# A change to a kernel

A Trainium2 kernel in raw Bass. Each change is traced through the code before it is run; then its result is given, and at the end why.

## The inputs

From the reference program:

~~~python
D_MODEL = 1024
BATCH = 1
SEQ = 256
DEPTH = 2
DEC_BATCH = 8
DEC_SEQ = 8
PAST_LEN = 1024
PAGE_SIZE = 128
N_EVEN = (DEPTH + 1) // 2
N_ODD = DEPTH // 2
HEAD_DIM = 64
BLK = 128
RMS_EPS = 1e-6
NEG = -1e30
A_Q_HEADS = D_MODEL // 128
A_KV_HEADS = A_Q_HEADS // 4
A_GQA = A_Q_HEADS // A_KV_HEADS
A_WINDOW = 128
A_Q_W = A_Q_HEADS * HEAD_DIM
A_KV_W = A_KV_HEADS * HEAD_DIM
B_WIDTH = D_MODEL // 2
B_GROUP_CH = 16
B_GROUPS = B_WIDTH // B_GROUP_CH
B_STATE = 64
C_WIDTH = D_MODEL // 2
C_BLOCKS = 8
C_BLOCK_W = C_WIDTH // C_BLOCKS
C_CONV = 4
C_POWER = 8.0
D_PAIRS = ((128, 1), (512, 4), (2048, 16))
D_N_GROUPS = 3
D_HEADS_PER = 4
D_QKV_W = D_N_GROUPS * D_HEADS_PER * HEAD_DIM
D_OUT_W = D_HEADS_PER * HEAD_DIM
T5_BUCKETS = 32
T5_MAX_DIST = 2048
T5_HEADS = A_Q_HEADS + D_N_GROUPS * D_HEADS_PER
MOE_GROUPS = 4
MOE_PER_GROUP = 4
MOE_EXPERTS = MOE_GROUPS * MOE_PER_GROUP
MOE_TOPK = 2
MOE_FF = 256
EVEN_IN = A_Q_W + 2 * A_KV_W + B_WIDTH
EVEN_OUT = A_Q_W + B_WIDTH
~~~

The reference program's inputs, by name, type and shape:

~~~text
x_prompt: float32 [1, 256, 1024]
x_sample: float32 [8, 8, 1024]
cache_a_kv: float32 [1, 8, 128, 2, 2, 64]
state_b: float32 [1, 8, 32, 64, 2]
state_c_h: float32 [1, 8, 512]
state_c_conv: float32 [1, 8, 3, 512]
cache_d_g0: float32 [1, 8, 128, 2, 4, 64]
cache_d_g1: float32 [1, 8, 512, 2, 4, 64]
cache_d_g2: float32 [1, 8, 1024, 2, 4, 64]
rel_table: float32 [32, 20]
norm_mix: float32 [2, 1024]
norm_ffn: float32 [2, 1024]
norm_final: float32 [1024]
w_in_even: float32 [1, 1024, 1280]
w_out_even: float32 [1, 1024, 1024]
sinks_a: float32 [1, 8]
s5_a_re: float32 [1, 32, 64]
s5_a_im: float32 [1, 32, 64]
s5_log_dt: float32 [1, 32]
s5_b_re: float32 [1, 32, 64, 16]
s5_b_im: float32 [1, 32, 64, 16]
s5_c_re: float32 [1, 32, 16, 64]
s5_c_im: float32 [1, 32, 16, 64]
s5_d: float32 [1, 512]
s5_glu_w: float32 [1, 512, 512]
s5_glu_b: float32 [1, 512]
w_in_odd: float32 [1, 1024, 3328]
w_out_odd: float32 [1, 768, 1024]
conv_w: float32 [1, 4, 512]
conv_b: float32 [1, 512]
gate_a_w: float32 [1, 8, 64, 64]
gate_a_b: float32 [1, 512]
gate_x_w: float32 [1, 8, 64, 64]
gate_x_b: float32 [1, 512]
lru_lambda: float32 [1, 512]
moe_router_g: float32 [2, 1024, 4]
moe_router_g_b: float32 [2, 4]
moe_router_e: float32 [2, 1024, 16]
moe_router_e_b: float32 [2, 16]
moe_w_gate: float32 [2, 16, 1024, 256]
moe_w_up: float32 [2, 16, 1024, 256]
moe_w_down: float32 [2, 16, 256, 1024]
~~~

## The kernel

This version passes the check below. Parts that the changes do not touch are left out, as marked.

~~~python
import math
from contextlib import ExitStack
import numpy as np
import concourse.bass as bass
from concourse import mybir
F32 = mybir.dt.float32
I32 = mybir.dt.int32
U32 = mybir.dt.uint32
BF16 = mybir.dt.bfloat16
ALU = mybir.AluOpType
ACT = mybir.ActivationFunctionType
AX = mybir.AxisListType
P = 128
D = 1024
KC = D // P
SEQ, NB, NS = 256, 8, 8
TOK = SEQ + NB * NS
ROWS = (P, P, NB * NS)
# ... lines 19 to 22 left out
G, GC, NST, CH = 32, 16, 64, 8
# ... lines 24 to 30 left out
E_N, FF, CAP = 16, 256, 64
PAIR_N = E_N // 2
SLOT = 6144
RING, SLOTS = 3, 6
# ... lines 35 to 41 left out
def bias_of(table, heads, dist, far, dil):
    ok = (0 <= dist) & (dist <= far) & (dist % dil == 0)
# ... lines 44 to 47 left out
    def __init__(self, tensor, size, at=0):
        self.tensor, self.size, self.at = tensor, size, at
    def take(self, *shape):
        n = int(np.prod(shape))
        assert self.at + n <= self.size, (self.at, n, self.size)
        ap = self.tensor[:, self.at:self.at + n]
        self.at += n
        names = "abcdef"[:len(shape)]
        if len(shape) > 1:
            ap = ap.rearrange("p (" + " ".join(names) + ") -> p " + " ".join(names),
                              **{c: s for c, s in zip(names[1:], shape[1:])})
        return ap
class Link:
    def __init__(self, eng, sem):
        self.eng, self.sem, self.n = eng, sem, 0
    def __call__(self, ins):
        self.n += 1
        ins.then_inc(self.sem, 1)
        self.eng.wait_ge(self.sem, self.n)
class Core:
    def __init__(self, nc, ctx):
        self.nc, self.ctx = nc, ctx
        sb = lambda name, shape, dt=F32: ctx.enter_context(nc.sbuf_tensor(name, shape, dt))
        self.ring = sb("ring", [P, RING * SLOT])
        self.resid = sb("resid", [P, 3, D])
        self.xnT = sb("xnT", [P, KC, TOK])
        self.ident = sb("ident", [P, P])
        self.small = sb("small", [P, 40 + 4 * KC])
        self.cols = self.small[:, 0:40]
        self.gains = self.small[:, 40:].rearrange("p (l k) -> p l k", l=4)
        self.stat = sb("stat", [P, 16])
        self.AR = 28900
# ... lines 80 to 85 stand in the diff
        self.items, self.need, self.temp, self.cleared = None, None, [], []
    def set_items(self, items):
        self.items, self.need, self.need_dn = items, [], []
        landed, down = [0] * SLOTS, [0] * SLOTS
        for i, (at, _, _) in enumerate(items):
            landed[at] += 16
# ... lines 92 to 101 stand in the diff
        sp.dma_start(self.slot(i)[:, n:SLOT], src[:, n:SLOT]).then_inc(self.ring_dn[at], 16)
# ... lines 103 to 109 stand in the diff
    def sem(self, name):
        self.temp.append(self.nc.alloc_semaphore(name))
        return self.temp[-1]
    def keep_sem(self, name):
        return self.nc.alloc_semaphore(name)
    def recycle(self):
# ... lines 116 to 118 left out
        while nums:
            n = 1
            while n < len(nums) and nums[n] == nums[0] + n:
                n += 1
# ... lines 123 to 131 stand in the diff
            return self.ring[:, at * SLOT:at * SLOT + n]
        end = self.AR - (SLOTS - 1 - at) * SLOT
# ... lines 134 to 139 stand in the diff
def ring_items(x):
    items = [(0, KC * 768, x["w_qkv"]), (1, KC * 512, x["w_u"]), (2, 4 * 512, x["w_glu"]),
             (0, 4 * D, x["w_out_even"][0]), (1, 4 * D, x["w_out_even"][1])]
    items += [(MOE_SLOTS[0][e % 6], SLOT, x["w_moe"][0, e]) for e in range(E_N)]
    items += [(1, KC * 512, x["w_xr"]), (1, KC * 512, x["w_gate_c"]), (0, KC * 768, x["w_q"]), (2, KC * 768, x["w_k"]),
# ... lines 145 to 148 left out
IT_XR, IT_GATE, IT_Q, IT_K, IT_V, IT_OUT_O, IT_MOE1 = (IT_MOE0 + E_N + i for i in range(7))
# ... lines 150 to 158 left out
        for t, rows in enumerate(ROWS):
# ... lines 160 to 165 left out
        v, link = nc.vector, Link(dve, own)
# ... lines 167 to 170 left out
        for t, rows in enumerate(ROWS):
            v.tensor_scalar(xn[0:rows, t], c.resid[0:rows, t], c.stat[0:rows, 6 + t:7 + t], None,
                            ALU.mult).then_inc(xn_ok, 1)
        for t, rows in enumerate(ROWS):
# ... lines 175 to 182 left out
        for t, rows in enumerate(ROWS):
# ... lines 184 to 201 left out
def even_arena(c):
    t = {}
    ar = Carve(c.arena, c.AR)
    t["qT"], t["qS"], t["kT"], t["v"] = ar.take(4, SEQ), ar.take(NB, 32), ar.take(TOK), ar.take(3, P)
    t["uT"] = ar.take(4, TOK)
    late = ar.take(640)
# ... lines 208 to 224 left out
    at = ar.at
# ... lines 226 to 228 left out
    ar = Carve(c.arena, t_end(at), at)
# ... lines 230 to 246 left out
    zero = Carve(c.ring, SLOT, 4 * D)
# ... lines 248 to 251 left out
def copy_cache(eng, dst, src, w, row, copies):
# ... lines 253 to 256 left out
    eng.dma_start(dst[:, n * row:(w - NS) * row], old[:, (NS + n) * row:w * row]).then_inc(copies, 16)
def copy_d_cache(eng, x, n, copies):
    copy_cache(eng, x[f"o_d{n}_old"], x[f"cache_d_g{n}"], CACHE[n], 2 * D_H * HD, copies)
def even_mixer_block(c, x, ev, copies, zeroed):
# ... lines 261 to 283 left out
    yT, ygT, xn, bbar, bbd, oS, vs = (ev[n] for n in ("yT", "ygT", "xn", "bbar", "bbd", "oS", "vs"))
# ... lines 285 to 287 left out
    late = ev["late"]
# ... lines 289 to 295 left out
    bank = lambda name: c.bank[BANK_JOBS.index(name) % 8]
# ... lines 297 to 300 left out
    def filled(eng, name):
        eng.wait_ge(full, BANK_JOBS.index(name) + 1)
    def emptied(eng, name):
        if name in ACT_JOBS:
            eng.wait_ge(a_empty, ACT_JOBS.index(name) + 1)
        else:
            eng.wait_ge(d_empty, DVE_JOBS.index(name) + 1)
    group = lambda j, par: 2 * j + par
    with nc.Block(no_gpsimd_drain=True) as block:
        @block.sync
        def _(sp):
            sp.dma_start(ev["in"], x["even_in"]).then_inc(ld_in, 16)
            for t, src in enumerate((x["x_prompt"][0, 0:P, :], x["x_prompt"][0, P:SEQ, :],
                                     x["x_sample"].rearrange("b s d -> (b s) d"))):
                sp.dma_start(c.resid[0:ROWS[t], t, :], src).then_inc(ld_x[t], 16)
# ... lines 316 to 318 left out
            sp.dma_start(late, x["even_late"]).then_inc(ld_late, 16)
# ... lines 320 to 324 left out
            for s in range(CH):
                sp.dma_start(U[GC * (CH - 1 - s):GC * (CH - s)],
                             bass.AP(tensor=x["u_rows"].tensor, offset=s * NCH,
                                     ap=[[TOK, GC], [GC * TOK, G], [1, NCH]])).then_inc(u_in, 16)
# ... lines 329 to 348 left out
        def _(pool):
# ... lines 350 to 378 left out
            for n in range(3):
                src, dst = ((pa, pb), (sm[20], sm[21]), (sm[22], sm[23]))[n], ((sm[20], sm[21]), (sm[22], sm[23]),
# ... lines 381 to 405 left out
        def _(pe):
# ... lines 407 to 550 left out
            for half in range(2):
                claim(pe, f"oS{half}")
                rows = slice(32 * half, 32 * half + 32)
                for kv in range(2):
                    cols = slice(64 * kv, 64 * kv + 64)
# ... lines 556 to 583 left out
        def _(act):
# ... lines 585 to 651 left out
            exps("S", 4, lambda n: SS[:, n // 2, n % 2, :])
# ... lines 653 to 673 left out
            nc.scalar.copy(oaT[:, :, P:2 * P], bank("o1")[:, :].rearrange("p (i t) -> p i t", i=4)).then_inc(a_empty, 1)
        @block.vector
        def _(dve):
# ... lines 677 to 765 left out
            pk = [pw[:, r].unsqueeze(3).broadcast_to(shape) for r in range(2)]
# ... lines 767 to 771 left out
            v.tensor_tensor(cpv[0], cpv[0], tmp, ALU.subtract).then_inc(cp_ok, 1)
# ... lines 773 to 775 left out
            v.scalar_tensor_tensor(cpv[1], cpv[1], -1.0, tmp, ALU.mult, ALU.subtract).then_inc(cp_ok, 1)
# ... lines 777 to 805 left out
            def stats(k, S, m, nm, sk, sink):
# ... lines 807 to 809 left out
                v.tensor_tensor(sk, sink, m, ALU.subtract).then_inc(sm_arg[k], 1)
# ... lines 811 to 817 left out
            for kv in range(2):
                filled(dve, "sS" + "AB"[kv])
                v.scalar_tensor_tensor(SS[:, kv], bank("sS" + "AB"[kv])[:, 0:2 * SK].rearrange("p (h k) -> p h k", h=2),
                                       SCALE, bs[:, kv].unsqueeze(1).broadcast_to([P, 2, SK]), ALU.mult, ALU.add).then_inc(d_empty, 1)
# ... lines 822 to 832 left out
            def normalise(k, n, view, shape):
# ... lines 834 to 836 left out
                v.tensor_tensor(view, view, st[k][:, 3, 0:n].unsqueeze(2).broadcast_to(shape), ALU.mult).then_inc(p_ok[k], 1)
# ... lines 838 to 863 left out
    c.recycle()
PAIR_ROWS = 2 * TOK
SKIP = 1.0e6
# ... lines 867 to 872 stand in the diff
    k[:, P:2 * P] = np.arange(P)[:, None] < np.arange(P)[None, :]
    k[:, 2 * P:3 * P] = 1.0
    for t in range(3):
        k[:, 3 * P + t] = t * P + np.arange(P)
    return k
def moe_arena(c, layer):
    ar = Carve(c.arena, c.AR - 3 * SLOT)
    t = {"xn": ar.take(3, D)}
    at = ar.at
    t["route_in"] = ar.take(3 * P + 4 + KC * 20 + 20)
    k = t["route_in"][:, 0:3 * P + 4]
# ... lines 884 to 890 stand in the diff
    t["S"] = yo[:, 0:3 * E_N * CAP // 2].bitcast(BF16).rearrange("p (t e s) -> p t e s", t=3, e=E_N)
    t["sg"] = ar.take(2, FF)
    ar.at = 6464
    at = ar.at
    t["xgT"] = c.arena[:, at:at + 2 * D].rearrange("p (i k m) -> p i k m", i=2, k=KC)
    ar.at += 2 * D
    first = Carve(c.arena, at + 2 * D, at + D)
    t |= {"lg": first.take(3, 20), "R_room": first.take(3 * E_N * 2), "gmax": first.take(3, 8), "g8": first.take(3, 8),
          "gi": first.take(3, 8), "e8": first.take(3, 8), "emax": first.take(3, 8), "ei": first.take(3, 8), "gidx": first.take(3),
          "oh": first.take(3, 4), "pick": first.take(3, 4, 4), "sum_room": first.take(3 * E_N // 2), "tri_room": first.take(P),
          "off": first.take(2, PAIR_N), "pq": first.take(4, PAIR_N)}
# ... lines 902 to 913 stand in the diff
    nc = c.nc
    m = moe_arena(c, layer)
    s = lambda what: c.sem(f"m{layer}_{what}")
    ld = s("router_in")
    done, added, turned_pe, turned, lg_pe = s("pe_out"), s("added"), s("pe_t"), s("turned"), s("pe_logits")
    sq_ok, ms_ok, rstd_ok, xn_ok, rows_out = s("sq"), s("ms"), s("rstd"), s("xn"), s("rows_out")
# ... lines 920 to 928 stand in the diff
    iota, tri, ones = k[:, 0:P], m["tri"][:, 0:P], m["tri"][:, P:2 * P]
# ... lines 930 to 937 stand in the diff
    where = {}
    for item, k0, n in items:
        w = c.slot(item)[:, 0:n * D].rearrange("p (k n) -> p k n", k=n)
        for q in range(n):
            where[k0 + q] = w[:, q, :]
    def gathered(eng, j):
        i = (j - 1) % XG
        eng.wait_ge(c.xg_in[i], 16 * (layer * loads[i] + (j - 1) // XG + 1))
    def scattered(eng, i, n):
        eng.wait_ge(c.y_out[i], y_base[i] + 16 * n)
    with nc.Block(no_gpsimd_drain=True) as block:
        @block.sync
        def _(sp):
            for e in early:
                c.load_item(sp, item0 + e)
            for t, rows in enumerate(ROWS):
                sp.wait_ge(xn_ok, t + 1)
                sp.dma_start(x["x_rows"][t * P:t * P + rows, :], xn[0:rows, t]).then_inc(rows_out, 16)
                if t == 0:
                    sp.wait_ge(done, 6)
# ... lines 958 to 977 stand in the diff
            def gather(j):
                pool.indirect_dma_start(out=xn[:, (j - 1) % XG], out_offset=None, in_=x["x_rows"],
                                        in_offset=bass.IndirectOffsetOnAxis(ap=gather_idx[:, j:j + 1], axis=0),
                                        bounds_check=TOK - 1, oob_is_err=False).then_inc(c.xg_in[(j - 1) % XG], 16)
            def scatter(j):
                pool.wait_ge(yo_a, j + 1)
                pool.wait_ge(yo_b, j + 1)
                pool.indirect_dma_start(out=x["y_rows"], out_offset=bass.IndirectOffsetOnAxis(ap=scatter_idx[:, j:j + 1], axis=0),
                                        in_=yo[:, j % 2], in_offset=None, bounds_check=PAIR_ROWS - 1,
                                        oob_is_err=False).then_inc(c.y_out[j % 2], 16)
# ... lines 988 to 993 left out
            pool.wait_ge(zeroed, 16)
            for j in range(LAST):
# ... lines 996 to 1002 stand in the diff
                for q in range(n_parts):
                    last = nc.tensor.matmul(c.bank[2 * t + h][:, :], parts[q][:, t * P:(t + 1) * P],
# ... lines 1005 to 1033 left out
            def turn(j):
                gathered(pe, j)
                pe.wait_ge(xt_ok, 2 * j)
                for q in range(KC):
                    last = nc.tensor.transpose(c.bank[q // 4][:, (q % 4) * P:(q % 4 + 1) * P], xn[:, (j - 1) % XG, q * P:(q + 1) * P],
                                               c.ident[:, :])
                last.then_inc(xt_pe, 1)
            def up(j):
                w = [c.slot(item0 + 2 * j + i)[:, 0:KC * 2 * FF].rearrange("p (k n) -> p k n", k=KC) for i in range(2)]
                c.arrived(pe, item0 + 2 * j)
# ... lines 1044 to 1049 stand in the diff
                                                start=(q == 0), stop=(q == KC - 1))
                last.then_inc(up_pe, 1)
            def turn_hidden(j):
                pe.wait_ge(hid_ok, j + 1)
                if j >= 1:
                    pe.wait_ge(ht_ok, j)
                for f in range(2):
                    last = nc.tensor.transpose(c.bank[6][:, f * P:(f + 1) * P], hid[:, j % 2, f * P:(f + 1) * P], c.ident[:, :])
                last.then_inc(ht_pe, 1)
            def down(j):
# ... lines 1060 to 1062 left out
                pe.wait_ge(ht_ok, j + 1)
                if j >= 1:
                    pe.wait_ge(yo_a, j)
                    pe.wait_ge(yo_b, j)
                else:
                    pe.wait_ge(idx_ok, 1)
                for h in range(2):
                    for f in range(2):
                        for i in range(2):
                            half = slice(64 * i, 64 * i + 64)
# ... lines 1073 to 1105 stand in the diff
            project(0, 1)
            project(1, 0)
            turn_rows(0)
            project(1, 1)
            pe.wait_ge(ld, ROUTER_LOADS)
            logits(0)
            turn_rows(1)
# ... lines 1113 to 1121 stand in the diff
                for u in range(t + 1):
                    nc.tensor.matmul(c.bank[7][:, 16 * t:16 * t + 16], tri if u == t else ones, m["sum"][:, u, :],
                                     start=(u == 0), stop=(u == t))
# ... lines 1125 to 1130 stand in the diff
            pe.wait_ge(S_ok, 3)
            for j in range(PAIR_N):
                for t in range(3):
                    last = nc.tensor.matmul(c.bank[5][:, 8 * j:8 * j + 8],
                                            m["S"][:, t, 2 * j:2 * j + 2, :].rearrange("p e s -> p (e s)"),
                                            m["R"][:, t, 2 * j:2 * j + 2, :].rearrange("p e q -> p (e q)"),
                                            start=(t == 0), stop=(t == 2))
            last.then_inc(idx_pe, 1)
            gather_first(1)
            for j in range(PAIR_N):
# ... lines 1141 to 1153 stand in the diff
            for t, rows in enumerate(ROWS):
                act.wait_ge(added, 2 * t + 2)
                nc.scalar.activation(xn[0:rows, t], c.resid[0:rows, t], ACT.Square,
# ... lines 1157 to 1160 left out
                nc.scalar.activation(xn[0:rows, t], c.resid[0:rows, t], ACT.Copy, scale=c.stat[0:rows, 6 + t:7 + t]).then_inc(xn_ok, 1)
# ... lines 1162 to 1165 left out
            for j in range(PAIR_N):
                act.wait_ge(up_pe, j + 1)
                if j >= 2:
                    act.wait_ge(hid_ok, j - 1)
                nc.scalar.activation(sg[:, j % 2], c.bank[2 + j % 2][:, 0:FF], ACT.Silu).then_inc(sg_ok, 1)
                act.wait_ge(ht_pe, j + 1)
# ... lines 1172 to 1184 stand in the diff
            def add(t):
                for h in range(2):
                    dve.wait_ge(done, 2 * t + h + 1)
                    r = c.resid[0:ROWS[t], t, h * 512:(h + 1) * 512]
                    ps = c.bank[2 * t + h][0:ROWS[t], :] if t < 2 else c.bank[4][64 * h:64 * h + 64, :]
# ... lines 1190 to 1202 left out
            def first_turned(h):
                dve.wait_ge(first_pe, h + 1)
                v.tensor_tensor(xgT[:, 0, 4 * h:4 * h + 4, :], c.bank[h][:, :].rearrange("p (k r) -> p k r", k=4),
                                c.gains[:, gain, 4 * h:4 * h + 4].unsqueeze(2).broadcast_to([P, 4, P]), ALU.mult).then_inc(xt_ok, 1)
            def xg_turned(j):
                dve.wait_ge(xt_pe, j)
                if j >= 2:
                    dve.wait_ge(up_pe, j - 1)
# ... lines 1211 to 1234 left out
            for t, rows in enumerate(ROWS):
                ins = v.scalar_tensor_tensor(m["lg"][0:rows, t], c.bank[6][0:rows, 32 * t:32 * t + 20], c.stat[0:rows, 6 + t:7 + t],
# ... lines 1237 to 1239 left out
            for t in range(3):
                ins = v.max(m["gmax"][:, t], m["g8"][:, t])
            link(ins)
            for t in range(3):
                ins = v.max_index(m["gi"].bitcast(U32)[:, t], m["gmax"][:, t], m["g8"][:, t])
# ... lines 1245 to 1253 left out
            for t in range(3):
                ins = v.max(m["emax"][:, t], m["e8"][:, t])
            link(ins)
            for t in range(3):
                ins = v.max_index(m["ei"].bitcast(U32)[:, t], m["emax"][:, t], m["e8"][:, t])
            link(ins)
            for q in range(2):
                ins = v.tensor_copy(m["eid"][:, q], m["ei"].bitcast(U32)[:, :, q])
            link(ins)
            for q in range(2):
                ins = v.scalar_tensor_tensor(m["eid"][:, q], m["gidx"], 4.0, m["eid"][:, q], ALU.mult, ALU.add)
            link(ins)
            for q in range(2):
                ins = v.tensor_tensor(m["sel"][:, q], iota[:, 0:E_N].unsqueeze(1).broadcast_to([P, 3, E_N]),
# ... lines 1268 to 1270 left out
            v.tensor_tensor(m["sum"], m["sel"][:, 0], m["sel"][:, 1], ALU.add).then_inc(sel_ok, 1)
            v.tensor_tensor(m["q"], m["emax"][:, :, 1], m["emax"][:, :, 0], ALU.subtract).then_inc(earg, 1)
# ... lines 1273 to 1277 left out
            v.tensor_tensor(m["Sf"], iota[:, 0:CAP].unsqueeze(1).unsqueeze(1).broadcast_to([P, 3, 2, CAP]),
                            m["tmp"][:, :, 0:2].unsqueeze(3).broadcast_to([P, 3, 2, CAP]), ALU.is_equal).then_inc(S0_ok, 1)
            for t in range(3):
                v.tensor_tensor(m["S"][:, t], iota[:, 0:CAP].unsqueeze(1).broadcast_to([P, E_N, CAP]),
                                m["tmp"][:, t].unsqueeze(2).broadcast_to([P, E_N, CAP]), ALU.is_equal).then_inc(S_ok, 1)
# ... lines 1283 to 1285 left out
            for i in range(2):
                half = slice(64 * i, 64 * i + 64)
                ins = v.tensor_copy(m["pq"][half], c.bank[5][half, 0:8 * PAIR_N].rearrange("p (j i q) -> p i q j", i=2, q=4)[:, i])
# ... lines 1289 to 1291 left out
            link(v.scalar_tensor_tensor(pq[:, 0], pq[:, 1], float(P), pq[:, 0], ALU.mult, ALU.add))
            link(v.scalar_tensor_tensor(off[:, 1], pq[:, 0], 2.0, off[:, 0], ALU.mult, ALU.add))
            link(v.tensor_tensor(off[:, 1], off[:, 1], pq[:, 2], ALU.add))
# ... lines 1295 to 1300 stand in the diff
            link(v.tensor_scalar(m["r"], m["q"], 1.0, None, ALU.add))
            link(v.reciprocal(m["r"], m["r"]))
            link(v.tensor_tensor(m["w"][:, 0], m["r"], m["gs"], ALU.mult))
# ... lines 1304 to 1306 left out
                link(v.tensor_reduce(m["pk"][:, q], m["tmp"], AX.X, ALU.add))
            link(v.tensor_scalar(m["ok"], m["pk"], float(CAP), None, ALU.is_lt))
            link(v.tensor_tensor(m["ok"], m["ok"], m["w"], ALU.mult))
            def pair_start(j):
                dve.wait_ge(sg_ok, j + 1)
                if j >= 2:
                    dve.wait_ge(ht_pe, j - 1)
                v.tensor_tensor(hid[:, j % 2], sg[:, j % 2], c.bank[2 + j % 2][:, FF:2 * FF], ALU.mult).then_inc(hid_ok, 1)
                if j + 1 < PAIR_N:
                    xg_turned(j + 1)
# ... lines 1317 to 1356 stand in the diff
                    last_gates()
                    rest()
                if j == 1:
# ... lines 1360 to 1376 stand in the diff
    nc = c.nc
    n = f"v{layer}_"
    w_in, up_pe, sg_ok, hid_ok = c.sem(n + "w"), c.sem(n + "pe_up"), c.sem(n + "silu"), c.sem(n + "hid")
    hid2, ht_pe, ht_ok, dn_pe, added = c.sem(n + "hid_gated"), c.sem(n + "pe_hT"), c.sem(n + "hT"), c.sem(n + "pe_down"), c.sem(n + "added")
# ... lines 1381 to 1385 left out
    with nc.Block(no_gpsimd_drain=True) as block:
        @block.sync
        def _(sp):
            with sp.If(overflow(sp) > 0):
                with sp.Fori(0, E_N) as e:
                    sp.wait_ge(added, 3 * e + 1)
                    sp.dma_start(wov, x["w_moe"][layer, bass.ds(e, 1)].rearrange("o p n -> (o p) n")).then_inc(w_in, 16)
        @block.tensor
        def _(pe):
            with pe.If(overflow(pe) > 0):
                with pe.Fori(0, E_N) as e:
                    pe.wait_ge(w_in, 16 * e + 16)
                    for t, rows in enumerate(ROWS):
# ... lines 1399 to 1402 left out
                        last.then_inc(up_pe, 1)
                        pe.wait_ge(hid2, 3 * e + t + 1)
                        for q in range(2):
                            last = nc.tensor.transpose(c.bank[4][:, q * P:(q + 1) * P], m["hid"][:, 0, q * P:(q + 1) * P], c.ident[:, :])
                        last.then_inc(ht_pe, 1)
                        pe.wait_ge(ht_ok, 3 * e + t + 1)
# ... lines 1409 to 1414 left out
        def _(act):
            with act.If(overflow(act) > 0):
                with act.Fori(0, E_N) as e:
                    for t, rows in enumerate(ROWS):
                        act.wait_ge(up_pe, 3 * e + t + 1)
                        nc.scalar.activation(m["sg"][0:rows, 0], c.bank[2][0:rows, 0:FF], ACT.Silu,
                                             scale=c.stat[0:rows, 6 + t:7 + t]).then_inc(sg_ok, 1)
                        act.wait_ge(ht_pe, 3 * e + t + 1)
                        nc.scalar.copy(m["hidT"][:, 0].rearrange("p k m -> p (k m)"), c.bank[4][:, 0:2 * P]).then_inc(ht_ok, 1)
        @block.vector
        def _(dve):
            with dve.If(overflow(dve) > 0):
                v = nc.vector
                v.tensor_copy(m["zero"][:, 0:1], m["gov"][:, 0, 0:1]).then_inc(added, 1)
                with dve.Fori(0, E_N) as e:
                    for t, rows in enumerate(ROWS):
                        dve.wait_ge(sg_ok, 3 * e + t + 1)
                        v.tensor_tensor(m["hid"][0:rows, 0], m["sg"][0:rows, 0], c.bank[2][0:rows, FF:2 * FF], ALU.mult)\
                            .then_inc(hid_ok, 1)
                        dve.wait_ge(hid_ok, 3 * e + t + 1)
                        v.tensor_tensor(m["hid"][0:rows, 0], m["hid"][0:rows, 0],
                                        m["gov"][0:rows, t, bass.ds(e, 1)].broadcast_to([rows, FF]), ALU.mult).then_inc(hid2, 1)
                        dve.wait_ge(dn_pe, 3 * e + t + 1)
                        for h in range(2):
                            r = c.resid[0:rows, t, h * 512:(h + 1) * 512]
                            ins = v.tensor_tensor(r, c.bank[5 + h][0:rows, :], r, ALU.add)
                        ins.then_inc(added, 1)
# ... lines 1442 to 1462 left out
def odd_arena(c):
    ar = Carve(c.arena, c.AR - 2 * SLOT)
# ... lines 1465 to 1482 left out
    at = ar.at
# ... lines 1484 to 1487 left out
    at = c.AR - 2 * SLOT
    t["B"] = [c.arena[:, at:at + STREAM[1]], c.arena[:, at + STREAM[1]:at + 2 * STREAM[1]]]
    ar = Carve(c.arena, c.AR, at + 2 * STREAM[1])
    t["S0"], t["PTn"] = ar.take(NALL), ar.take(3, P)
    t["S1"] = c.ring[:, SLOT + KC * 512:SLOT + KC * 512 + NALL]
    zero = Carve(c.ring, 3 * SLOT, 2 * SLOT)
    t["s0"], t["s1"], t["pt0"] = zero.take(4, 3, P), zero.take(4, 3, 2 * P), zero.take(4, 3, P)
    return t
def odd_mixer_block(c, x, od, copies):
# ... lines 1497 to 1508 left out
    xn, xc, xp, xs, r, a, ig, st = (od[n] for n in ("xn", "xc", "xp", "xs", "r", "a", "ig", "st"))
    ga, gx = (od["gates"][:, 512 * i:512 * i + 512].rearrange("p (i m) -> p i m", i=4) for i in range(2))
    S, PT, PTn, rows_o = [od["S0"], od["S1"]], [od["PT0"], od["PT1"]], od["PTn"], od["rows_o"]
# ... lines 1512 to 1521 left out
    bank = lambda name: c.bank[ODD_BANK_JOBS.index(name) % 8]
# ... lines 1523 to 1526 left out
    def filled(eng, name):
        eng.wait_ge(full, ODD_BANK_JOBS.index(name) + 1)
    def emptied(eng, name):
        if name in ODD_ACT_JOBS:
            eng.wait_ge(a_empty, ODD_ACT_JOBS.index(name) + 1)
        else:
            eng.wait_ge(d_empty, ODD_DVE_JOBS.index(name) + 1)
    def stream_in(eng, n):
        eng.wait_ge(b_in[n % 2], 16 * (n // 2 + 1))
    with nc.Block(no_gpsimd_drain=True) as block:
        @block.sync
        def _(sp):
# ... lines 1539 to 1541 left out
            sp.dma_start(od["gates"], x["odd_gates"]).then_inc(ld, 16)
# ... lines 1543 to 1560 left out
            sp.dma_start(x["o_d_v"][0:SEQ].rearrange("(t p) n -> p t n", p=P), vt[:, 0:2]).then_inc(out, 16)
            sp.dma_start(x["o_d_v"][SEQ:TOK], vt[0:64, 2]).then_inc(out, 16)
# ... lines 1563 to 1580 left out
        def _(pe):
# ... lines 1582 to 1587 left out
            def gates(i):
# ... lines 1589 to 1681 left out
            def sample_out(half):
# ... lines 1683 to 1689 left out
                for n in range(NCHUNK):
                    if n % 4 == 0 and n < 8:
                        stream_in(pe, 4 + 2 * half + n // 4)
                    for b in range(4):
                        src = v_big[n // 4][:, b, n % 4, :] if n < 8 else v_small[:, b, :]
# ... lines 1695 to 1877 left out
        def _(dve):
# ... lines 1879 to 1929 left out
            for i in range(4):
# ... lines 1931 to 1936 left out
                for t in range(1, 4):
                    v.scalar_tensor_tensor(out_p, xp[:, i, t:t + SEQ], cw[t], out_p, ALU.mult, ALU.add)
                    ins = v.scalar_tensor_tensor(out_s, xs[:, i, :, t:t + NS], cw[t], out_s, ALU.mult, ALU.add)
# ... lines 1940 to 1942 left out
            for i in range(4):
                emptied(dve, f"gx{i}")
                ins = v.tensor_scalar(r[:, i], r[:, i], p[:, i:i + 1], None, ALU.mult)
# ... lines 1946 to 1965 left out
            for i in range(4):
                ins = v.tensor_copy(st[:, i, 12:36].rearrange("p (b j) -> p b j", b=NB), xs[:, i, :, NS:NS + 3])
# ... lines 1968 to 2098 left out
def packed(a):
# ... lines 2100 to 2147 left out
    gates = np.zeros((2, 2, 64, 4, 2, 64), np.float32)
# ... lines 2149 to 2155 left out
        for half in range(2):
# ... lines 2157 to 2203 left out
~~~

## The check

Each version is built for the chip and then run in the instruction-level simulator with its race detector on. The run must end, and the outputs must be finite and agree with the reference within bounds. A version can fail by a data race, a semaphore race, a deadlock, NaN or inf, wrong values, a read of memory that it has not written, or a refusal by the build. The simulator fills memory that was never written with NaN and refuses most reads of bytes that still belong to an earlier tile.

## Change 1, to the kernel above

~~~diff
--- before.py
+++ after.py
@@ -80,6 +80,7 @@
         self.arena = sb("arena", [P, self.AR])
         self.bank = [ctx.enter_context(nc.psum_tensor(f"bank{i}", [P, 512], F32)) for i in range(8)]
         self.ring_in = [nc.alloc_semaphore(f"ring_in{i}") for i in range(SLOTS)]
+        self.ring_hi = [nc.alloc_semaphore(f"ring_hi{i}") for i in range(SLOTS)]
         self.ring_dn = [nc.alloc_semaphore(f"ring_dn{i}") for i in range(SLOTS)]
         self.xg_in = [nc.alloc_semaphore(f"xg_in{i}") for i in range(3)]
         self.y_out = [nc.alloc_semaphore(f"y_out{i}") for i in range(2)]
@@ -92,10 +93,11 @@
             down[at] += 16 * is_expert(i)
             self.need.append(landed[at])
             self.need_dn.append(down[at])
-    def load_up(self, sp, i):
+    def load_up(self, sp, i, half):
         at, _, src = self.items[i]
-        n = KC * 2 * FF
-        sp.dma_start(self.slot(i, n), src[:, 0:n]).then_inc(self.ring_in[at], 16)
+        n = KC * FF
+        sp.dma_start(self.slot(i)[:, half * n:(half + 1) * n], src[:, half * n:(half + 1) * n])\
+            .then_inc((self.ring_in, self.ring_hi)[half][at], 16)
     def load_down(self, sp, i):
         at, _, src = self.items[i]
         n = KC * 2 * FF
@@ -103,7 +105,8 @@
     def load_item(self, sp, i):
         at, n, src = self.items[i]
         if is_expert(i):
-            self.load_up(sp, i)
+            self.load_up(sp, i, 0)
+            self.load_up(sp, i, 1)
             self.load_down(sp, i)
         else:
             sp.dma_start(self.slot(i, n), src).then_inc(self.ring_in[at], 16)
@@ -123,9 +126,9 @@
             self.nc.gpsimd.sem_clear(range(nums[0], nums[0] + n))
             nums = nums[n:]
         self.cleared, self.temp = self.temp, []
-    def keep_clock_up(self, bank, n):
+    def keep_clock_up(self, bank, n, cols=512):
         for _ in range(n):
-            self.nc.tensor.matmul(bank[:, :], self.ident[:, :], self.resid[:, 0, 0:512], start=True, stop=True)
+            self.nc.tensor.matmul(bank[:, 0:cols], self.ident[:, :], self.resid[:, 0, 0:cols], start=True, stop=True)
     def slot(self, i, n=SLOT):
         at = self.items[i][0]
         if at < RING:
@@ -134,6 +137,8 @@
         return self.arena[:, end - SLOT:end - SLOT + n]
     def arrived(self, eng, i):
         eng.wait_ge(self.ring_in[self.items[i][0]], self.need[i])
+    def arrived_high(self, eng, i):
+        eng.wait_ge(self.ring_hi[self.items[i][0]], self.need_dn[i])
     def arrived_down(self, eng, i):
         eng.wait_ge(self.ring_dn[self.items[i][0]], self.need_dn[i])
 MOE_SLOTS = ((5, 4, 2, 3, 0, 1), (2, 1, 4, 5, 3, 0))
@@ -867,6 +872,8 @@
 ROUTER_LOADS = 16
 LAST = PAIR_N - 1
 XG = 3
+SUM_BANKS = ((1, 2), (3, 7))
+SUM_FIRST = 6
 def route_consts():
     k = np.zeros((P, 3 * P + 4), np.float32)
     k[:, 0:P] = np.arange(P)[None, :]
@@ -884,7 +891,7 @@
     t["k"], t["rb"] = k, t["route_in"][:, 3 * P + 4 + KC * 20:3 * P + 4 + KC * 20 + 20]
     t["wr"] = t["route_in"][:, 3 * P + 4:3 * P + 4 + KC * 20].rearrange("p (k n) -> p k n", n=20)
     late = Carve(c.arena, at + 3 * P + 4 + KC * 20 + 20, at)
-    t["G"], t["diag"] = late.take(TOK), late.take(2, 64)
+    t["G"] = [late.take(TOK), t["xn"][:, 1, 0:TOK]]
     ar.at = 3904
     yo = ar.take(2 * D)
     t["yo"] = yo.rearrange("p (i d) -> p i d", i=2)
@@ -902,12 +909,16 @@
     t |= {"hid": ar.take(2, FF), "hidT": ar.take(2, 2, P), "Sf": ar.take(3, 2, CAP), "idx": ar.take(2, PAIR_N),
           "ge": ar.take(3, 4), "gs": ar.take(3), "q": ar.take(3), "r": ar.take(3), "w": ar.take(2, 3),
           "eid": ar.take(2, 3), "sel": ar.take(2, 3, E_N), "pos": ar.take(3, E_N), "tmp": ar.take(3, E_N), "pk": ar.take(2, 3),
-          "ok": ar.take(2, 3), "gov": ar.take(3, E_N), "cnt": ar.take(1), "zero": ar.take(E_N), "g7": ar.take(3, 2), "g7b": ar.take(3, 2)}
+          "ok": ar.take(2, 3), "gov": ar.take(3, E_N), "cnt": ar.take(1), "zero": ar.take(E_N), "g7": ar.take(3, 4), "g7b": ar.take(3, 4)}
+    t["gates"] = [[t["hid"][:, 1, 0:P], t["hid"][:, 1, P:2 * P], t["sg"][:, 1, 0:P]],
+                  [t["Sf"][:, i].rearrange("p e s -> p (e s)") for i in range(3)]]
     t["sum"] = t["sum_room"].bitcast(BF16).rearrange("p (t e) -> p t e", t=3)
     t["tri"] = t["tri_room"].bitcast(BF16)
     t["R"] = t["R_room"].bitcast(BF16).rearrange("p (t e q) -> p t e q", t=3, e=E_N)
-    back = c.AR - (2, 3)[layer] * SLOT
-    t["yp"] = c.arena[:, back:back + 3 * 2 * D].rearrange("p (t m) -> p t m", t=3)
+    at = ((c.ring, 4096), (c.ring, 0), (c.ring, 2 * D)) if layer == 0 else \
+        [(c.arena, c.AR - 3 * SLOT + 2 * D * i) for i in range(3)]
+    t["yp"] = [room[:, (SLOT if layer == 0 and i == 0 else 0) + k:(SLOT if layer == 0 and i == 0 else 0) + k + 2 * D]
+               for i, (room, k) in enumerate(at)]
     t["wov"] = c.arena[:, c.AR - SLOT:c.AR]
     return t
 def moe_block(c, x, layer, name, parts, items, zeroed):
@@ -920,9 +931,9 @@
     own, earg, eok, tri_ok = s("own"), s("exp_arg"), s("exp"), s("tri")
     sel_ok, pos_pe, S0_ok, S_ok, idx_pe, idx_ok = s("sel"), s("pe_pos"), s("onehot0"), s("onehot"), s("pe_idx"), s("idx")
     first_pe, xt_pe, xt_ok = s("pe_x_first"), s("pe_xT"), s("xT")
-    up_pe, sg_ok, hid_ok, ht_pe, ht_ok = s("pe_up"), s("silu"), s("hidden"), s("pe_hT"), s("hT")
+    up_mid, up_pe, sg_ok, hid_ok, ht_pe, ht_ok = s("pe_up_half"), s("pe_up"), s("silu"), s("hidden"), s("pe_hT"), s("hT")
     dn_pe, yo_a, yo_b = s("pe_down"), s("yo_lo"), s("yo_hi")
-    yp_in, gate_ok, gate_pe, gate_sb, diag_ok, sum_pe = [s(f"rows_in{t}") for t in range(3)], s("gates"), s("pe_gates"), s("gates_sb"), s("diag"), s("pe_sum")
+    yp_in, gate_ok, gate_pe, gate_sb, earlier_ok, sum_pe = [s(f"rows_in{t}") for t in range(3)], s("gates"), s("pe_gates"), s("gates_sb"), s("earlier"), s("pe_sum")
     xg_zero = s("xg_zero")
     gain, xn, xgT, yo, sg, hid, hidT = 2 + layer, m["xn"], m["xgT"], m["yo"], m["sg"], m["hid"], m["hidT"]
     k = m["k"]
@@ -930,8 +941,8 @@
     gather_idx, scatter_idx = m["idx"].bitcast(U32)[:, 0], m["idx"].bitcast(U32)[:, 1]
     item0, early, late = ((IT_MOE0, (2, 3), (4, 5)), (IT_MOE1, (4,), (5,)))[layer]
     after = {j: [item0 + e for e in (2 * j + 6, 2 * j + 7) if e < E_N] for j in range(PAIR_N)}
-    odd_w = {5: [IT_XR, IT_Q], 7: [IT_K]} if layer == 0 else {}
-    y_scatters = [len(range(i, LAST, 2)) for i in range(2)]
+    odd_w = {5: [IT_XR], 7: [IT_K]} if layer == 0 else {}
+    y_scatters = [len(range(i, LAST - 1, 2)) for i in range(2)]
     y_base = [16 * layer * n for n in y_scatters]
     loads = [len([j for j in range(1, PAIR_N) if (j - 1) % XG == i]) for i in range(XG)]
     n_parts = len(parts)
@@ -958,20 +969,27 @@
                     for e in late:
                         c.load_item(sp, item0 + e)
             for j in range(PAIR_N):
-                for item in after[j]:
+                if after[j]:
+                    sp.wait_ge(up_mid, j + 1)
+                    for item in after[j]:
+                        c.load_up(sp, item, 0)
                     sp.wait_ge(up_pe, j + 1)
-                    c.load_up(sp, item)
+                    for item in after[j]:
+                        c.load_up(sp, item, 1)
                 sp.wait_ge(dn_pe, j + 1)
                 for item in after[j]:
                     c.load_down(sp, item)
-                if j == LAST - 1:
+                if j == LAST - 2:
                     for i in range(2):
                         scattered(sp, i, y_scatters[i])
                     rows = x["y_rows"].rearrange("(t two) d -> t (two d)", two=2)
                     for t in range(3):
-                        sp.dma_start(m["yp"][0:ROWS[t], t], rows[t * P:t * P + ROWS[t], :]).then_inc(yp_in[t], 16)
+                        sp.dma_start(m["yp"][t][0:ROWS[t]], rows[t * P:t * P + ROWS[t], :]).then_inc(yp_in[t], 16)
                 for item in odd_w.get(j, []):
                     c.load_item(sp, item)
+            if layer == 0:
+                sp.wait_ge(earlier_ok, 3)
+                c.load_item(sp, IT_Q)
         @block.gpsimd
         def _(pool):
             nc.gpsimd.memset(xn[64:P, 2], 0.0).then_inc(xg_zero, 1)
@@ -996,7 +1014,8 @@
                 if 1 + XG + j < PAIR_N:
                     pool.wait_ge(xt_pe, j + 1)
                     gather(1 + XG + j)
-                scatter(j)
+                if j < LAST - 1:
+                    scatter(j)
         @block.tensor
         def _(pe):
             def project(t, h):
@@ -1044,6 +1063,10 @@
                 c.arrived(pe, item0 + 2 * j + 1)
                 pe.wait_ge(xt_ok, 2 * j + 2)
                 for q in range(KC):
+                    if q == KC // 2:
+                        last.then_inc(up_mid, 1)
+                        c.arrived_high(pe, item0 + 2 * j)
+                        c.arrived_high(pe, item0 + 2 * j + 1)
                     for i in range(2):
                         half = slice(64 * i, 64 * i + 64)
                         last = nc.tensor.matmul(c.bank[2 + j % 2][half, :], xgT[:, j % 2, q, half], w[i][:, q, :],
@@ -1073,33 +1096,20 @@
                             last = nc.tensor.matmul(c.bank[4 + h][half, :], hidT[:, j % 2, f, half],
                                                     w[i][:, f, h * 512:(h + 1) * 512], start=(f == 0), stop=(f == 1))
                 last.then_inc(dn_pe, 1)
-            def turn_gates():
-                pe.wait_ge(gate_ok, 3)
+            def turn_gates(i):
+                pe.wait_ge(gate_ok, 6)
+                if i == 1:
+                    pe.wait_ge(gate_sb, 1)
                 for t, rows in enumerate(ROWS):
-                    last = nc.tensor.transpose(c.bank[7][:, t * P:t * P + rows], m["Sf"][0:rows, t].rearrange("p e s -> p (e s)"),
-                                               c.ident[0:rows, 0:rows])
+                    last = nc.tensor.transpose(c.bank[7][:, t * P:t * P + rows], m["gates"][i][t][0:rows], c.ident[0:rows, 0:rows])
                 last.then_inc(gate_pe, 1)
-            def sum_samples():
-                pe.wait_ge(gate_sb, 1)
-                pe.wait_ge(yp_in[2], 16)
-                pe.wait_ge(diag_ok, 1)
-                pe.wait_ge(hid_ok, PAIR_N)
-                for q in range(2):
-                    for h in range(2):
-                        nc.tensor.matmul(c.bank[0][64 * h:64 * h + 64, :], m["diag"][0:64, q, :],
-                                         m["yp"][0:64, 2, q * D + h * 512:q * D + (h + 1) * 512], start=(q == 0), stop=False)
-            def sum_last():
-                y7 = yo[:, LAST % 2]
-                pe.wait_ge(yo_a, PAIR_N)
-                pe.wait_ge(yo_b, PAIR_N)
+            def sum_rows(i, t, h):
+                nc.tensor.matmul(c.bank[SUM_BANKS[t][h]][:, :], m["G"][i][:, t * P:(t + 1) * P],
+                                 yo[:, (LAST - 1 + i) % 2, h * 512:(h + 1) * 512], start=(i == 0), stop=(i == 1)).then_inc(sum_pe, 1)
+            def sum_samples(i):
                 for h in range(2):
-                    last = nc.tensor.matmul(c.bank[0][64 * h:64 * h + 64, :], m["G"][:, SEQ:TOK], y7[:, h * 512:(h + 1) * 512],
-                                            start=False, stop=True)
-                last.then_inc(sum_pe, 1)
-                for t, banks in enumerate(((1, 2), (3, 7))):
-                    for h in range(2):
-                        nc.tensor.matmul(c.bank[banks[h]][:, :], m["G"][:, t * P:(t + 1) * P], y7[:, h * 512:(h + 1) * 512],
-                                         start=True, stop=True).then_inc(sum_pe, 1)
+                    nc.tensor.matmul(c.bank[0][64 * h:64 * h + 64, :], m["G"][i][:, SEQ:TOK],
+                                     yo[:, (LAST - 1 + i) % 2, h * 512:(h + 1) * 512], start=(i == 0), stop=(i == 1)).then_inc(sum_pe, 1)
             for item, _, _ in items:
                 c.arrived(pe, item)
             project(0, 0)
@@ -1113,9 +1123,12 @@
             project_samples(0, n_parts - 3)
             logits(1)
             project_samples(n_parts - 3, n_parts)
+            c.keep_clock_up(c.bank[7], 3, 256)
             turn_rows(2)
+            c.keep_clock_up(c.bank[7], 1, 256)
             logits(2)
-            c.keep_clock_up(c.bank[4], 3)
+            c.keep_clock_up(c.bank[5], 5)
+            c.keep_clock_up(c.bank[5], 1, 256)
             pe.wait_ge(tri_ok, 1)
             pe.wait_ge(sel_ok, 1)
             for t in range(3):
@@ -1125,6 +1138,7 @@
             for u in range(3):
                 last = nc.tensor.matmul(c.bank[7][:, 64:80], ones, m["sum"][:, u, :], start=(u == 0), stop=(u == 2))
             last.then_inc(pos_pe, 1)
+            c.keep_clock_up(c.bank[5], 2, 256)
             pe.wait_ge(S0_ok, 1)
             pe.wait_ge(xn_ok, 3)
             gather_first(0)
@@ -1141,13 +1155,29 @@
                 up(j)
                 if j + 1 < PAIR_N:
                     turn(j + 1)
+                if j == LAST:
+                    pe.wait_ge(gate_sb, 2)
+                    pe.wait_ge(yo_a, LAST)
+                    pe.wait_ge(yo_b, LAST)
+                    sum_rows(0, 0, 0)
                 turn_hidden(j)
                 if j == LAST:
-                    sum_samples()
+                    sum_rows(0, 0, 1)
                 down(j)
-                if j == 1:
-                    turn_gates()
-            sum_last()
+                if j == 0:
+                    turn_gates(0)
+                if j == LAST - 2:
+                    turn_gates(1)
+            sum_samples(0)
+            sum_rows(0, 1, 0)
+            sum_rows(0, 1, 1)
+            pe.wait_ge(yo_a, PAIR_N)
+            pe.wait_ge(yo_b, PAIR_N)
+            sum_rows(1, 0, 0)
+            sum_rows(1, 0, 1)
+            sum_rows(1, 1, 0)
+            sum_rows(1, 1, 1)
+            sum_samples(1)
         @block.scalar
         def _(act):
             act.dma_start(m["route_in"], x["route_in"][layer]).then_inc(ld, 16)
@@ -1172,13 +1202,13 @@
                 nc.scalar.copy(hidT[:, j % 2].rearrange("p f m -> p (f m)"), c.bank[6][:, 0:2 * P]).then_inc(ht_ok, 1)
                 act.wait_ge(dn_pe, j + 1)
                 if j < 2:
-                    act.wait_ge(gate_ok, 3)
+                    act.wait_ge(gate_ok, 6)
                 else:
                     scattered(act, j % 2, j // 2)
                 nc.scalar.copy(yo[:, j % 2, 0:512], c.bank[4][:, :]).then_inc(yo_a, 1)
-                if j == 2:
-                    act.wait_ge(gate_pe, 1)
-                    nc.scalar.copy(m["G"], c.bank[7][:, 0:TOK]).then_inc(gate_sb, 1)
+                if j in (1, LAST - 1):
+                    act.wait_ge(gate_pe, 1 + j // (LAST - 1))
+                    nc.scalar.copy(m["G"][j // (LAST - 1)], c.bank[7][:, 0:TOK]).then_inc(gate_sb, 1)
         @block.vector
         def _(dve):
             v, link = nc.vector, Link(dve, own)
@@ -1295,6 +1325,7 @@
             link(v.tensor_tensor(off[:, 0], off[:, 0], pq[:, 0], ALU.add))
             v.tensor_copy(m["idx"].bitcast(U32), off).then_inc(idx_ok, 1)
             first_turned(1)
+            v.tensor_reduce(m["cnt"], c.bank[7][:, 64:80], AX.X, ALU.max)
             dve.wait_ge(eok, 2)
             link(v.tensor_reduce(m["gs"], m["ge"], AX.X, ALU.add))
             v.reciprocal(m["gs"], m["gs"])
@@ -1317,40 +1348,42 @@
             def pair_end(j):
                 dve.wait_ge(dn_pe, j + 1)
                 if j < 2:
-                    dve.wait_ge(gate_ok, 3)
+                    dve.wait_ge(gate_ok, 6)
                 else:
                     scattered(dve, j % 2, j // 2)
                 v.tensor_copy(yo[:, j % 2, 512:D], c.bank[5][:, :]).then_inc(yo_b, 1)
             def last_gates():
                 g7 = [m["g7"], m["g7b"]]
                 for q in range(2):
-                    ins = v.tensor_tensor(g7[q], m["sel"][:, q, :, E_N - 2:E_N], m["ok"][:, q].unsqueeze(2).broadcast_to([P, 3, 2]), ALU.mult)
+                    ins = v.tensor_tensor(g7[q], m["sel"][:, q, :, E_N - 4:E_N], m["ok"][:, q].unsqueeze(2).broadcast_to([P, 3, 4]), ALU.mult)
                 link(ins)
                 link(v.tensor_tensor(g7[0], g7[0], g7[1], ALU.add))
                 dve.wait_ge(first_pe, 2)
-                for t in range(3):
-                    v.tensor_tensor(m["Sf"][:, t], m["S"][:, t, E_N - 2:E_N, :], g7[0][:, t].unsqueeze(2).broadcast_to([P, 2, CAP]),
-                                    ALU.mult).then_inc(gate_ok, 1)
+                for i in range(2):
+                    for t in range(3):
+                        v.tensor_tensor(m["gates"][i][t].rearrange("p (e s) -> p e s", e=2),
+                                        m["S"][:, t, E_N - 4 + 2 * i:E_N - 2 + 2 * i, :],
+                                        g7[0][:, t, 2 * i:2 * i + 2].unsqueeze(2).broadcast_to([P, 2, CAP]), ALU.mult).then_inc(gate_ok, 1)
             def rest():
                 link(v.tensor_tensor(m["pk"], m["w"], m["ok"], ALU.subtract))
                 link(v.tensor_tensor(m["gov"], m["sel"][:, 0], m["pk"][:, 0].unsqueeze(2).broadcast_to([P, 3, E_N]), ALU.mult))
                 link(v.tensor_tensor(m["tmp"], m["sel"][:, 1], m["pk"][:, 1].unsqueeze(2).broadcast_to([P, 3, E_N]), ALU.mult))
                 link(v.tensor_tensor(m["gov"], m["gov"], m["tmp"], ALU.add))
                 link(v.tensor_tensor(m["gov"], m["gov"], c.stat[:, 6:9].unsqueeze(2).broadcast_to([P, 3, E_N]), ALU.mult))
-                link(v.tensor_reduce(m["gs"][:, 0:1], c.bank[7][:, 64:80], AX.X, ALU.max))
-                link(v.tensor_scalar(m["gs"][:, 0:1], m["gs"][:, 0:1], float(CAP), 0.0, ALU.subtract, ALU.max))
-                link(v.tensor_copy(m["cnt"].bitcast(I32), m["gs"][:, 0:1]))
+                link(v.tensor_scalar(m["cnt"], m["cnt"], float(CAP), 0.0, ALU.subtract, ALU.max))
+                link(v.tensor_copy(m["cnt"].bitcast(I32), m["cnt"]))
             def earlier_only():
-                link(v.tensor_scalar(m["pk"], m["eid"], float(E_N - 2), None, ALU.is_lt))
+                link(v.tensor_scalar(m["pk"], m["eid"], float(E_N - 4), None, ALU.is_lt))
                 link(v.tensor_tensor(m["ok"], m["ok"], m["pk"], ALU.mult))
-                for q in range(2):
-                    ins = v.tensor_tensor(m["diag"][0:64, q], c.ident[0:64, 0:64], m["ok"][0:64, q, 2:3].broadcast_to([64, 64]), ALU.mult)
-                ins.then_inc(diag_ok, 1)
             def earlier_rows(t):
                 dve.wait_ge(yp_in[t], 16)
-                r = c.resid[:, t]
+                rows = ROWS[t]
+                r = c.resid[0:rows, t]
                 for q in range(2):
-                    link(v.scalar_tensor_tensor(r, m["yp"][:, t, q * D:(q + 1) * D], m["ok"][:, q, t:t + 1], r, ALU.mult, ALU.add))
+                    ins = v.scalar_tensor_tensor(r, m["yp"][t][0:rows, q * D:(q + 1) * D], m["ok"][0:rows, q, t:t + 1], r, ALU.mult, ALU.add)
+                    if q == 0:
+                        link(ins)
+                ins.then_inc(earlier_ok, 1)
             for j in range(PAIR_N):
                 pair_start(j)
                 if j == 0:
@@ -1360,17 +1393,18 @@
                     earlier_only()
                 if j == LAST:
                     earlier_rows(0)
+                    earlier_rows(1)
                 pair_end(j)
-            earlier_rows(1)
-            dve.wait_ge(sum_pe, 1)
+            earlier_rows(2)
+            def add_rows(n, r, bank):
+                dve.wait_ge(sum_pe, n)
+                v.tensor_tensor(r, bank, r, ALU.add)
+            dve.wait_ge(earlier_ok, 3)
+            for t in range(2):
+                for h in range(2):
+                    add_rows(SUM_FIRST + 2 * t + h + 1, c.resid[:, t, h * 512:(h + 1) * 512], c.bank[SUM_BANKS[t][h]][:, :])
             for h in range(2):
-                r = c.resid[0:64, 2, h * 512:(h + 1) * 512]
-                v.tensor_tensor(r, c.bank[0][64 * h:64 * h + 64, :], r, ALU.add)
-            for t, banks in enumerate(((1, 2), (3, 7))):
-                for h in range(2):
-                    dve.wait_ge(sum_pe, 2 + 2 * t + h)
-                    r = c.resid[:, t, h * 512:(h + 1) * 512]
-                    v.tensor_tensor(r, c.bank[banks[h]][:, :], r, ALU.add)
+                add_rows(SUM_FIRST + 5 + h, c.resid[0:64, 2, h * 512:(h + 1) * 512], c.bank[0][64 * h:64 * h + 64, :])
     c.recycle()
     return m
 def overflow_block(c, x, layer, m):
~~~

### Trace

1. Hunks, in order.
- Core: new `ring_hi` semaphores. `load_up` now takes a half of 2048 words; half 0 increments `ring_in`, half 1 `ring_hi`. `arrived_high` waits with `need_dn`.
- `keep_clock_up` gains a column count.
- Arena: `G` becomes two buffers (late room, `xn[:, 1]`). `g7`/`g7b` widen to 4. `gates` lies in `hid[:, 1]`, `sg[:, 1]` and `Sf`. `yp` moves to ring rooms in layer 0.
- Semaphores `up_mid` and `earlier_ok` arrive; `diag_ok` goes. `y_scatters` drops to j = 0..5, and IT_Q's load moves.
- SP: split reloads, and `yp` loads at j = 5. Pool: no scatter for j = 6.
- PE: filler matmuls in banks 7 and 5, `turn_gates(i)`, sums for pairs 6 and 7 in banks 0, 1, 2, 3, 7.
- ACT: copies of `G` at j = 1 and j = 6. DVE: early `cnt`, six gates, masked rows, final adds.

2. Halves of the up weights. `w` is viewed `(k n)` with n = 512, so words 0..2047 are q = 0..3, which `q == KC // 2` separates exactly. `ring_in` still gets 16 per item, as `landed` counts. `ring_hi` gets 16 per expert only, as `down[at] += 16 * is_expert(i)` counts. At j = 0, `last.then_inc(up_mid, 1)` sits on the q = 3, i = 1 matmul. SP waits `up_mid` 1 and overwrites words 0..2047 of the slots of items 0 and 1 with items 6 and 7. PE then reads only words 2048..4095, and half 1 waits for `up_pe`. The Trainium skill's TensorE page states that matmuls complete in program order, so the increment covers q = 0..3. PE passed both `arrived` waits before that increment, so `ring_in` never has two loads of one slot in flight. j = 4 reloads 14 and 15; j = 5..7 reload nothing. Closed.

3. Arena space. `ar.at` is 6464 + 2048 = 8512. Then hid 512, hidT 512, Sf 384, idx 16, ge 12, gs/q/r 9, w and eid 12, sel 96, pos 48, tmp 48, pk and ok 12, gov 48, cnt 1, zero 16, g7 and g7b 24: 1750 words. The end is 10262, against 28900 - 18432 = 10468. It fits. The late room has 568 words for `G[0]`'s 320.

4. Does an early `G[0]` destroy live constants? It covers iota and neighbours. ACT writes it after `gate_pe` 1; PE's first transposes waited for `gate_ok` 6, which DVE raises after building every one-hot and index. `ones` and `tri` for PE come from `m["tri"]`. Closed. `G[1]` covers `xn[:, 1]`. Buffers are (j-1)%3, so buffer 1 serves j = 2 and 5; `turn(5)` precedes `down(6)`, and ACT waits `dn_pe` 7 before the copy. Closed.

5. Gates in `hid[:, 1]` and `sg[:, 1]`. DVE writes them at j = 0 after `pair_start(0)`, which uses index 0. Could pair 1 overwrite them before PE transposes? PE order is `down(0)`, `turn_gates(0)`, `up(1)`. ACT's Silu of j = 1 waits `up_pe` 2, behind the transposes; DVE's `hid[:, 1]` waits `sg_ok` 2. Both are ordered. `Sf` was last read by the first gather, and `first_pe` 2 is awaited. `S` lies in `yo`; both `yo` writers wait `gate_ok` 6. The experts are 12, 13 for i = 0 and 14, 15 for i = 1, matching pairs 6 and 7.

6. Bank 7. `cnt` now reads columns 64:80 before DVE raises any `gate_ok`, so `turn_gates(0)` cannot overwrite them earlier. The `cnt` reduction has no link of its own; the later `link(...)` operations on the in-order queue complete after it and come before its use in `rest()`. `turn_gates(1)` waits `gate_sb` 1, so ACT has read the first set. ACT's waits are 1 + 1//6 = 1 and 1 + 6//6 = 2.

7. Filler matmuls. They read `resid[:, 0]`, complete before `turn_rows(0)` could read it. Bank 5 is overwritten after `logits(2)`, and again before the index matmuls, which start afresh. The bank 7 filler stands before the position matmuls on the same engine. Whether `turn_rows(2)` puts its transposes in bank 7, where the single filler before `logits(2)` would hit a pending read, is decided by left-out lines. No printed line shows such a use.

8. Scatter counts. `range(0, 6, 2)` and `range(1, 6, 2)` give 3 each. Pool scatters j = 0..5, so each semaphore rises 48. ACT and DVE at j = 6 wait for 3 on index 0, and at j = 7 for 3 on index 1. Layer 1 starts from base 48. All are met.

9. `yp`, layer 0. `yp[0]` is ring words 10240..12287, `yp[1]` 0..2047, `yp[2]` 2048..4095. Slots 0 and 1 are last held by experts 10 and 11, and SP waits `dn_pe` 6, so pair 5 has finished. IT_XR fills 6144..10239, disjoint from `yp[0]`. IT_Q overwrites slot 0 only after `earlier_ok` 3, raised by the second operation of each row group. IT_K takes slot 2 (expert 14) after `dn_pe` 8. Layer 1 uses 10468..16611, exactly slot 3, last held by expert 10. Closed.

10. Last-trip banks. `sum_rows(0, 0, 0)` writes bank 1 after `up(7)`, which waited `xt_ok` 16, so `turn(7)`'s result has been read. Bank 2 is written after `turn_hidden(7)` (`hid_ok` 8), so pairs 6 and 7 no longer need banks 2 and 3. Bank 7 follows `gate_sb` 2. `yo[0]` is ready at `yo_a` and `yo_b` 7; `yo[1]` at 8. Each group starts at i = 0 and adds at i = 1 with no other start in its bank and quadrants. Bank 0's two groups lie on partitions 0-63 and 64-127, separate quadrants, so one start does not clear the other's bits.

11. `sum_pe`: the first pass gives 1, 2, then samples 3, 4, then 5, 6. The second gives 7, 8, 9, 10, then samples 11, 12. DVE waits 7 to 10 and 11, 12; each matches its bank. At 11 DVE reads bank 0's lower quadrants while PE may write the upper ones; the Trainium skill's PSUM page reports different quadrants of one bank as clean.

12. Cycles and values. DVE's `earlier_rows(0)` and `(1)` at j = 7 need only scatters through pair 5, after `pair_start(7)` has fed PE. `earlier_rows(2)` follows `pair_end(7)`; SP's final wait needs only that. No cycle. Each pair weight is applied once: `eid < 12` from `y_rows`, 12..15 through `G`. `dve.wait_ge(earlier_ok, 3)` orders the residual adds.

13. Weighing. No printed line yields a failure. The riskiest new access is the gates placed in `sg[:, 1]` and `hid[:, 1]`, closed by `turn_gates(0)` standing before `up(1)`. The remaining doubts are the hidden bank of `turn_rows(2)` and the two-quadrant access of bank 0. A pass is forecast.

Verdict before the run: it passes the check (chance of passing: 82 in 100).

### Result

The version passed the check. It also gave the right result on a Trainium2 chip.

## Why change 1 passed

A near version failed with a data race:

~~~text
PsumBankConflict: PSUM bank conflict (core 0): DVE READ(bank7) and the earlier PE WRITE(bank7) both use PSUM bank 7, partitions 0-31, and nothing orders them: the earlier instruction is PE instruction #723 and engine DVE is only synchronized with PE instructions through #711.
Prior Instruction I-1646 :  PE Matmult out=[dt.float32@bank7_set+128:[[512, 128], [1, 128]]] in=[dt.float32@ident_set:[[128, 128], [1, 128]], dt.float32@arena_set+8896:[[28900, 128], [1, 128]]] start_tensor_calc=True stop_tensor_calc=True is_transpose=True tile_size=(128, 128) tile_position=(0, 0) 
[cut]
~~~

From that version to this one:

~~~diff
--- before.py
+++ after.py
@@ -1326,4 +1326,5 @@
             v.tensor_copy(m["idx"].bitcast(U32), off).then_inc(idx_ok, 1)
             first_turned(1)
+            v.tensor_reduce(m["cnt"], c.bank[7][:, 64:80], AX.X, ALU.max)
             dve.wait_ge(eok, 2)
             link(v.tensor_reduce(m["gs"], m["ge"], AX.X, ALU.add))
@@ -1370,7 +1371,6 @@
                 link(v.tensor_tensor(m["gov"], m["gov"], m["tmp"], ALU.add))
                 link(v.tensor_tensor(m["gov"], m["gov"], c.stat[:, 6:9].unsqueeze(2).broadcast_to([P, 3, E_N]), ALU.mult))
-                link(v.tensor_reduce(m["gs"][:, 0:1], c.bank[7][:, 64:80], AX.X, ALU.max))
-                link(v.tensor_scalar(m["gs"][:, 0:1], m["gs"][:, 0:1], float(CAP), 0.0, ALU.subtract, ALU.max))
-                link(v.tensor_copy(m["cnt"].bitcast(I32), m["gs"][:, 0:1]))
+                link(v.tensor_scalar(m["cnt"], m["cnt"], float(CAP), 0.0, ALU.subtract, ALU.max))
+                link(v.tensor_copy(m["cnt"].bitcast(I32), m["cnt"]))
             def earlier_only():
                 link(v.tensor_scalar(m["pk"], m["eid"], float(E_N - 4), None, ALU.is_lt))
~~~

The weak point is PSUM bank 7. `last = nc.tensor.matmul(c.bank[7][:, 64:80], ones, ...` leaves the expert counts there, and `turn_gates(0)` later transposes gates over columns 0 to 319. The near version still read the counts inside `rest()`, after `last_gates()` had raised `gate_ok` to 6. That value is all `turn_gates(0)` waits for beyond `down(0)`, so the PE write and the DVE read were unordered.

The message names a transpose into bank 7 at column 128 from `arena_set+8896`. `hid` starts at 8512, so 8896 is `hid[:, 1, P:2 * P]`, the t = 1 gate of set 0. The DVE read is cut off; it is likely the `c.bank[7][:, 64:80]` reduction in `rest()`.

Here `v.tensor_reduce(m["cnt"], c.bank[7][:, 64:80], AX.X, ALU.max)` stands ahead of every `gate_ok` increment, so the same wait orders it. The rule, from the message, is that two engines' accesses to one bank and partitions need an order; the skill's PSUM page agrees.

In the kernel before the change `turn_gates()` followed `down(1)`, which needs `hid_ok` 2, which DVE raises in `pair_start(1)` after `rest()`. Moving it to j = 0 removed that protection.

The trace in hindsight. Step 6 decided it: it places the `cnt` reduction before any `gate_ok`, which is exactly what the near version lacked. Step 13 ranked the gates in `sg[:, 1]` and `hid[:, 1]` as riskiest, while the near failure was in bank 7, but its closing line holds. Recounted: the arena end 10262 against 10468, `hid[:, 1]`'s upper half at 8896, 3 scatters per index, `sum_pe` up to 12. Step 7 left the bank of `turn_rows(2)` open because its lines are left out; the simulator and chip runs show no failure there.

To carry over. When a write to a shared PSUM bank is moved earlier in one engine's stream, recheck every other engine's last access to the same bank and quadrants: it must precede the increment that the moved write waits for, since a later semaphore may have been the only order before.
